# Retiming the last fox key pair, the MLA rope-key copies and the memory square sums across ScalarE, VectorE and GpSimd

A Trainium2 kernel in raw Bass, reviewed for correctness before it was run.

## The reference

~~~python
import jax, jax.numpy as jnp
from jax import lax
import numpy as np
D_MODEL = 1024
BATCH = 1
SEQ = 512
DEPTH = 1
DEC_BATCH = 1
DEC_SEQ = 64
PAST_LEN = 256
CHUNK = 64
Q_BLOCK = 128
N_MEM = 256
FOX_HEADS = 8
FOX_HEAD_DIM = 64
FOX_WIDTH = FOX_HEADS * FOX_HEAD_DIM
MLA_HEADS = 8
MLA_NOPE_DIM = 64
MLA_ROPE_DIM = 32
MLA_V_DIM = 64
MLA_WIDTH = MLA_HEADS * MLA_V_DIM
MLA_Q_RANK = 384
MLA_KV_RANK = 256
MIX_WIDTH = FOX_WIDTH + MLA_WIDTH
MEM_HEADS = 4
MEM_HEAD_DIM = 128
MEM_WIDTH = MEM_HEADS * MEM_HEAD_DIM
D_FF = -(-8 * D_MODEL // (3 * 256)) * 256
ROPE_THETA = 10000.0
RMS_EPS = 1e-6
FORGET_BIAS_INIT = 3.0
FOX_SCALE = FOX_HEAD_DIM ** -0.5
MLA_SCALE = (MLA_NOPE_DIM + MLA_ROPE_DIM) ** -0.5
MEM_SCALE = MEM_HEAD_DIM ** -0.5
IN_SPLITS = (FOX_WIDTH, FOX_WIDTH, FOX_WIDTH, FOX_HEADS, MLA_Q_RANK, MLA_KV_RANK, MLA_ROPE_DIM)
IN_WIDTH = 3 * FOX_WIDTH + FOX_HEADS + MLA_Q_RANK + MLA_KV_RANK + MLA_ROPE_DIM
kernel_name = "hybrid_fox_mla_streaming_step"
def rms_norm(x, g):
    xf = x.astype(jnp.float32)
    y = xf * lax.rsqrt(jnp.mean(xf * xf, axis=-1, keepdims=True) + RMS_EPS)
    return (y * g.astype(jnp.float32)).astype(x.dtype)
def rope_tables(pos):
    half = MLA_ROPE_DIM // 2
    inv = ROPE_THETA ** (-jnp.arange(half, dtype=jnp.float32) / half)
    ang = pos.astype(jnp.float32)[:, None] * inv[None, :]
    return jnp.cos(ang), jnp.sin(ang)
def apply_rope(x, cos, sin):
    xf = x.astype(jnp.float32)
    x1, x2 = jnp.split(xf, 2, axis=-1)
    return jnp.concatenate([x1 * cos - x2 * sin, x2 * cos + x1 * sin], axis=-1).astype(x.dtype)
def attend(q, k, v, q_pos, k_pos, scale, unit, q_bias=None, k_bias=None):
    s = jnp.einsum("bqhd,bkhd->bhqk", q, k).astype(jnp.float32) * scale
    if q_bias is not None:
        s = s + jnp.swapaxes(q_bias, 1, 2)[..., :, None] - jnp.swapaxes(k_bias, 1, 2)[..., None, :]
    visible = (k_pos[None, :] // unit) <= (q_pos[:, None] // unit)
    s = jnp.where(visible, s, -jnp.inf)
    p = jax.nn.softmax(s, axis=-1).astype(v.dtype)
    return jnp.einsum("bhqk,bkhd->bqhd", p, v)
def attend_blocks(q, k, v, q_pos, k_pos, scale, unit, q_bias=None, k_bias=None):
    B, T, H, dk = q.shape
    nb = T // Q_BLOCK
    qb = jnp.swapaxes(q.reshape(B, nb, Q_BLOCK, H, dk), 0, 1)
    pb = q_pos.reshape(nb, Q_BLOCK)
    if q_bias is None:
        out = lax.map(lambda a: attend(a[0], k, v, a[1], k_pos, scale, unit), (qb, pb))
    else:
        bb = jnp.swapaxes(q_bias.reshape(B, nb, Q_BLOCK, H), 0, 1)
        out = lax.map(lambda a: attend(a[0], k, v, a[1], k_pos, scale, unit, a[2], k_bias), (qb, pb, bb))
    return jnp.swapaxes(out, 0, 1).reshape(B, T, H, v.shape[-1])
def project_mixers(h, pos, w_in, b_f, g_cq, w_uq, g_ckv):
    B, T, _ = h.shape
    z = h @ w_in
    offs = np.cumsum(IN_SPLITS)[:-1].tolist()
    q_f, k_f, v_f, f_logit, c_q, c_kv, k_r = jnp.split(z, offs, axis=-1)
    fox_q = q_f.reshape(B, T, FOX_HEADS, FOX_HEAD_DIM)
    fox_k = k_f.reshape(B, T, FOX_HEADS, FOX_HEAD_DIM)
    fox_v = v_f.reshape(B, T, FOX_HEADS, FOX_HEAD_DIM)
    logf = jax.nn.log_sigmoid((f_logit + b_f).astype(jnp.float32))
    cos, sin = rope_tables(pos)
    q_m = (rms_norm(c_q, g_cq) @ w_uq).reshape(B, T, MLA_HEADS, MLA_NOPE_DIM + MLA_ROPE_DIM)
    q_nope, q_rope = jnp.split(q_m, [MLA_NOPE_DIM], axis=-1)
    mla_q = jnp.concatenate([q_nope, apply_rope(q_rope, cos[:, None, :], sin[:, None, :])], axis=-1)
    ckv = rms_norm(c_kv, g_ckv)
    kr = apply_rope(k_r, cos, sin)
    return fox_q, fox_k, fox_v, logf, mla_q, ckv, kr
def mla_keys_values(ckv, kr, w_ukv):
    B, S, _ = ckv.shape
    kv = (ckv @ w_ukv).reshape(B, S, MLA_HEADS, MLA_NOPE_DIM + MLA_V_DIM)
    k_nope, v = jnp.split(kv, [MLA_NOPE_DIM], axis=-1)
    k = jnp.concatenate([k_nope, jnp.broadcast_to(kr[:, :, None, :], (B, S, MLA_HEADS, MLA_ROPE_DIM))], axis=-1)
    return k, v
def memory_kv(mem, g_mem_src, w_mk, w_mv):
    B, M, _ = mem.shape
    m = rms_norm(mem, g_mem_src)
    return ((m @ w_mk).reshape(B, M, MEM_HEADS, MEM_HEAD_DIM),
            (m @ w_mv).reshape(B, M, MEM_HEADS, MEM_HEAD_DIM))
def trunk_layer(x, pos, mem_k, mem_v, past, w):
    (g_mix, w_in, b_f, g_cq, w_uq, g_ckv, w_ukv, g_fox_out, g_mla_out, w_o,
     g_mem, w_mq, w_mo, g_ffn, w_gate, w_up, w_down) = w
    B, T, _ = x.shape
    h = rms_norm(x, g_mix)
    fox_q, fox_k, fox_v, logf, mla_q, ckv, kr = project_mixers(h, pos, w_in, b_f, g_cq, w_uq, g_ckv)
    if past is None:
        cum = jnp.cumsum(logf, axis=1)
        fox_o = attend_blocks(fox_q, fox_k, fox_v, pos, pos, FOX_SCALE, 1, cum, cum)
        mk, mv = mla_keys_values(ckv, kr, w_ukv)
        mla_o = attend_blocks(mla_q, mk, mv, pos, pos, MLA_SCALE, CHUNK)
    else:
        c_fk, c_fv, c_lf, c_ckv, c_kr = past
        P = c_fk.shape[1]
        k_pos = jnp.arange(P + T, dtype=jnp.int32)
        cum = jnp.cumsum(jnp.concatenate([c_lf.astype(jnp.float32), logf], axis=1), axis=1)
        fox_o = attend(fox_q, jnp.concatenate([c_fk, fox_k], axis=1), jnp.concatenate([c_fv, fox_v], axis=1),
                       pos, k_pos, FOX_SCALE, 1, cum[:, P:], cum)
        mk, mv = mla_keys_values(jnp.concatenate([c_ckv, ckv], axis=1), jnp.concatenate([c_kr, kr], axis=1), w_ukv)
        mla_o = attend(mla_q, mk, mv, pos, k_pos, MLA_SCALE, CHUNK)
    mixed = jnp.concatenate([rms_norm(fox_o.reshape(B, T, FOX_WIDTH), g_fox_out),
                             rms_norm(mla_o.reshape(B, T, MLA_WIDTH), g_mla_out)], axis=-1)
    x = x + mixed @ w_o
    q = (rms_norm(x, g_mem) @ w_mq).reshape(B, T, MEM_HEADS, MEM_HEAD_DIM)
    s = jnp.einsum("bqhd,bmhd->bhqm", q, mem_k).astype(jnp.float32) * MEM_SCALE
    p = jax.nn.softmax(s, axis=-1).astype(mem_v.dtype)
    o = jnp.einsum("bhqm,bmhd->bqhd", p, mem_v).reshape(B, T, MEM_WIDTH)
    x = x + o @ w_mo
    hf = rms_norm(x, g_ffn)
    x = x + (jax.nn.silu(hf @ w_gate) * (hf @ w_up)) @ w_down
    return x, (fox_k, fox_v, logf, ckv, kr)
def setup_inputs(seed: int = 0) -> dict:
    key = jax.random.key(seed)
    ks = iter(jax.random.split(key, 40))
    f32 = jnp.float32
    def nrm(shape, scale=1.0):
        return jax.random.normal(next(ks), shape, f32) * scale
    def gain(n):
        return 1.0 + nrm((DEPTH, n), 0.02)
    L = DEPTH
    return {
        "x_prompt": nrm((BATCH, SEQ, D_MODEL)),
        "x_sample": nrm((DEC_BATCH, DEC_SEQ, D_MODEL)),
        "mem_prompt": nrm((BATCH, N_MEM, D_MODEL)),
        "cache_fox_k": nrm((L, DEC_BATCH, PAST_LEN, FOX_HEADS, FOX_HEAD_DIM)),
        "cache_fox_v": nrm((L, DEC_BATCH, PAST_LEN, FOX_HEADS, FOX_HEAD_DIM)),
        "cache_fox_logf": jax.nn.log_sigmoid(FORGET_BIAS_INIT + nrm((L, DEC_BATCH, PAST_LEN, FOX_HEADS))),
        "cache_mla_ckv": nrm((L, DEC_BATCH, PAST_LEN, MLA_KV_RANK)),
        "cache_mla_kr": nrm((L, DEC_BATCH, PAST_LEN, MLA_ROPE_DIM)),
        "cache_mem_k": nrm((L, DEC_BATCH, N_MEM, MEM_HEADS, MEM_HEAD_DIM)),
        "cache_mem_v": nrm((L, DEC_BATCH, N_MEM, MEM_HEADS, MEM_HEAD_DIM)),
        "g_mix": gain(D_MODEL),
        "w_in": nrm((L, D_MODEL, IN_WIDTH), D_MODEL ** -0.5),
        "b_f": FORGET_BIAS_INIT + nrm((L, FOX_HEADS), 0.1),
        "g_cq": gain(MLA_Q_RANK),
        "w_uq": nrm((L, MLA_Q_RANK, MLA_HEADS * (MLA_NOPE_DIM + MLA_ROPE_DIM)), MLA_Q_RANK ** -0.5),
        "g_ckv": gain(MLA_KV_RANK),
        "w_ukv": nrm((L, MLA_KV_RANK, MLA_HEADS * (MLA_NOPE_DIM + MLA_V_DIM)), MLA_KV_RANK ** -0.5),
        "g_fox_out": gain(FOX_WIDTH),
        "g_mla_out": gain(MLA_WIDTH),
        "w_o": nrm((L, MIX_WIDTH, D_MODEL), MIX_WIDTH ** -0.5),
        "g_mem_src": gain(D_MODEL),
        "w_mk": nrm((L, D_MODEL, MEM_WIDTH), D_MODEL ** -0.5),
        "w_mv": nrm((L, D_MODEL, MEM_WIDTH), D_MODEL ** -0.5),
        "g_mem": gain(D_MODEL),
        "w_mq": nrm((L, D_MODEL, MEM_WIDTH), D_MODEL ** -0.5),
        "w_mo": nrm((L, MEM_WIDTH, D_MODEL), MEM_WIDTH ** -0.5),
        "g_ffn": gain(D_MODEL),
        "w_gate": nrm((L, D_MODEL, D_FF), D_MODEL ** -0.5),
        "w_up": nrm((L, D_MODEL, D_FF), D_MODEL ** -0.5),
        "w_down": nrm((L, D_FF, D_MODEL), D_FF ** -0.5),
        "g_final": 1.0 + nrm((D_MODEL,), 0.02),
    }
def reference(x_prompt, x_sample, mem_prompt, cache_fox_k, cache_fox_v, cache_fox_logf,
              cache_mla_ckv, cache_mla_kr, cache_mem_k, cache_mem_v,
              g_mix, w_in, b_f, g_cq, w_uq, g_ckv, w_ukv, g_fox_out, g_mla_out, w_o,
              g_mem_src, w_mk, w_mv, g_mem, w_mq, w_mo, g_ffn, w_gate, w_up, w_down, g_final):
    t_p = x_prompt.shape[1]
    t_s = x_sample.shape[1]
    past_len = cache_fox_k.shape[2]
    pos_p = jnp.arange(t_p, dtype=jnp.int32)
    pos_s = past_len + jnp.arange(t_s, dtype=jnp.int32)
    xp, xs = x_prompt, x_sample
    rows_p, rows_s, mem_p = [], [], []
    for l in range(DEPTH):
        w = (g_mix[l], w_in[l], b_f[l], g_cq[l], w_uq[l], g_ckv[l], w_ukv[l], g_fox_out[l], g_mla_out[l], w_o[l],
             g_mem[l], w_mq[l], w_mo[l], g_ffn[l], w_gate[l], w_up[l], w_down[l])
        mk_p, mv_p = memory_kv(mem_prompt, g_mem_src[l], w_mk[l], w_mv[l])
        xp, rp = trunk_layer(xp, pos_p, mk_p, mv_p, None, w)
        past = (cache_fox_k[l], cache_fox_v[l], cache_fox_logf[l], cache_mla_ckv[l], cache_mla_kr[l])
        xs, rs = trunk_layer(xs, pos_s, cache_mem_k[l], cache_mem_v[l], past, w)
        rows_p.append(rp)
        rows_s.append(rs)
        mem_p.append((mk_p, mv_p))
    y_prompt = rms_norm(xp, g_final)
    y_sample = rms_norm(xs, g_final)
    p_fox_k = jnp.stack([r[0] for r in rows_p])
    p_fox_v = jnp.stack([r[1] for r in rows_p])
    p_fox_logf = jnp.stack([r[2] for r in rows_p])
    p_mla_ckv = jnp.stack([r[3] for r in rows_p])
    p_mla_kr = jnp.stack([r[4] for r in rows_p])
    p_mem_k = jnp.stack([m[0] for m in mem_p])
    p_mem_v = jnp.stack([m[1] for m in mem_p])
    s_fox_k = jnp.stack([r[0] for r in rows_s])
    s_fox_v = jnp.stack([r[1] for r in rows_s])
    s_fox_logf = jnp.stack([r[2] for r in rows_s])
    s_mla_ckv = jnp.stack([r[3] for r in rows_s])
    s_mla_kr = jnp.stack([r[4] for r in rows_s])
    return (y_prompt, y_sample, p_fox_k, p_fox_v, p_fox_logf, p_mla_ckv, p_mla_kr, p_mem_k, p_mem_v,
            s_fox_k, s_fox_v, s_fox_logf, s_mla_ckv, s_mla_kr)
_drawn_inputs = setup_inputs
def setup_inputs(seed=0):
    import zlib
    import numpy as np
    out = dict(_drawn_inputs(seed))
    spreads = {}
    factors = {'g_cq': 5.288,
     'g_ckv': 3.034,
     'g_fox_out': 5.478,
     'g_mla_out': 5.395,
     'g_mem_src': 2.948,
     'g_mem': 8.0,
     'g_ffn': 5.029,
     'g_final': 7.551,
     'cache_mla_ckv': 8.0,
     'cache_mla_kr': 4.365}
    for name, (base, spread) in spreads.items():
        noise = np.random.default_rng([zlib.crc32(name.encode()), seed]).standard_normal(out[name].shape)
        drawn = base * np.exp(spread * noise) if base else spread * noise
        out[name] = __import__('jax').numpy.asarray(drawn.astype(out[name].dtype))
    for name, factor in factors.items():
        out[name] = (out[name] * factor).astype(out[name].dtype)
    return out
~~~

## The kernel before

This version passed the check below.

Parts that the change does not touch are left out, as marked.

~~~python
from contextlib import ExitStack
import numpy as np
import concourse.bass as bass
from concourse import mybir
F32 = mybir.dt.float32
F32R = mybir.dt.float32r
BF16 = mybir.dt.bfloat16
ALU = mybir.AluOpType
ACT = mybir.ActivationFunctionType
AX = mybir.AxisListType.X
D = 1024
TP, TS = 512, 64
T = TP + TS
HT = T // 2
PAST = 256
NK = TP + PAST + TS
HK = NK // 2
H, HD = 8, 64
QR, KVR, RD = 384, 256, 32
NM, MH, MD = 256, 4, 128
FF = 2816
KT = D // 128
FT = FF // 128
TT = 5
WB = 1024
FOX_SCALE = HD ** -0.5
MLA_SCALE = (HD + RD) ** -0.5
MEM_SCALE = MD ** -0.5
EPS = 1e-6
BIG = 3.0e38
MASKED = -1.0e30
B_G, B_CQ2, B_CKV, B_V, B_QK = 0, 4, 5, 7, 11
B_UQ = (19, 21, 22, 24)
B_KV = (20, 23)
B_WOF, B_MK, B_WOM, B_MV, B_MQ = (25, 26, 28, 30), (27, 29, 31, 33), (32, 34, 36, 38), (35, 37, 39, 41), (40, 42, 43, 44)
B_MO = 45
B_FRONT = 49
BLOCK_COLS = [768 if b < 4 or b in B_UQ else 1024 for b in range(B_FRONT)]
BLOCK_AT = [sum(BLOCK_COLS[:b]) for b in range(B_FRONT + 1)]
DOWN_K = (8, 8, 6)
TICKS = 80
LAST = 96
QK_AT = (1, 3, 5, 7, 10, 12, 15, 17, 20, 22)
UQ_AT = (25, 34, 38, 48, 50, 56, 64, 70)
KP_AT = (30, 40, 54, 60)
V_AT = ((27, 32, 33, 42, 43, 44, 45), (52, 53, 58, 62, 63, 66, 67))
RB_AT = (23, 28, 36, 46, 68, 74, 80, 86)
FC_AT = 59
FR_AT = 72
WO_AT = (76, 78, 82, 84, 88, 90, 92, 94)
CHUNKS = sorted([t + k for t in UQ_AT + KP_AT + RB_AT + WO_AT + (FR_AT,) for k in (0, 1)]
# ... lines 52 to 55 left out
FILLER_END = {14: QK_AT[1], 15: QK_AT[3], 16: QK_AT[5], 17: QK_AT[7], 18: QK_AT[9], 19: UQ_AT[1] + 1, 20: V_AT[0][6], 21: UQ_AT[3] + 1, 22: UQ_AT[5] + 1, 23: V_AT[1][6],
              24: UQ_AT[7] + 1, 25: WO_AT[1] + 1, 26: WO_AT[3] + 1, 28: WO_AT[5] + 1, 30: WO_AT[7] + 1}
G_MIX, G_CQ, G_CKV, G_OUT, G_MEM, G_FFN, G_FIN, G_SRC, G_BF = 0, 8, 11, 13, 21, 29, 37, 45, 53
C_GAIN, C_ID, C_TABQ, C_TABK, C_MASK = 0, 64, 192, 192 + T, 192 + 2 * T
C_END = C_MASK + 256
S_EPS, S_RCM, S_RC2, S_T10, S_F10, S_NMAX, S_SUM, S_RI, S_COL, S_RCC, S_MCOL, S_MRC = (
    0, 1, 6, 11, 21, 31, 36, (56, 80), 66, 71, 76, 78)
S_LSD, S_LRC = S_SUM, S_SUM + 10
def tok(tt):
    return 128 if tt < 4 else TS
def build(nc, i_, o_, cum_dram):
# ... lines 67 to 187 left out
    with ExitStack() as ctx:
        ps = ctx.enter_context(nc.psum_tensor("ps", [128, 8, 512], F32))
        flat = ps[:, :, :].rearrange("p a b -> p (a b)")
        def sem(name):
            return ctx.enter_context(nc.semaphore(name))
# ... lines 193 to 198 left out
        def f(ap):
            return ap.bitcast(F32)
        def need(eng, s, value, i=0, per=0):
            if isinstance(i, int):
                if value + per * i > 0:
# ... lines 204 to 265 left out
        PAIR_QK = (3, 0, 1, 2, 3, 0, 1, 2)
        PAIR_WOM = (3, 0, 1, 3, 0, 1, 3, 0)
        PAIR_MQ = (3, 0, 2, 2)
        PAIR_MO = (2, 1, 0, 3, 2, 1, 0, 3)
        P_AT = (0, 128, 384, 768, 1280)
# ... lines 271 to 283 left out
        T_OF = {0: 2, 1: 3, 2: 1, 3: 4}
        t_hi = [th[0][:, :, :], th[1][:, :, :], th[2][:, :, :], hhi[:, 0:4, x_high]]
        t_lo = [tl[0][:, :, :], tl[1][:, :, :], tl[2][:, :, :], hlo[:, 0:4, x_high]]
        W_X = [(t[:, 0:4, x_low], l[:, 0:4, x_low]) for t, l in ((hhi, hlo),)] + [(hhi[:, 4:8, x_low], hlo[:, 4:8, x_low])] \
            + [(t_hi[n], t_lo[n]) for n in range(4)] + [(hhi[:, 4:8, x_high], hlo[:, 4:8, x_high])]
        W_T = {2: 17, 3: 18, 4: 19, 5: 20}
        NW = FT - 2
        DOWN = [(m, c) for c in range(3) for m in range(2)] + [(m, c) for m in range(2, KT) for c in range(3)]
        DOWN_W = [128 * DOWN_K[c] for m, c in DOWN]
        V_S, V_G1, V_U2, V_U3, V_L2, V_L3, V_UH, V_U4, V_L4, V_U1, V_G2, V_GR, V_L6, V_HID = 1, 5, 6, 7, 8, 9, 10, 11, 12, 13, 14, 15, 16, 17
        V_OVER = {V_G1: 1, V_U2: 2, V_U3: 3, V_UH: 4, V_U4: 5, V_U1: 6, V_G2: 7, V_GR: 8, V_HID: 9}
        V_0, V_N = 8, 17
        V_LAST = V_0 + V_N * (NW - 1)
        W_FREE = {1: V_G2, 2: V_U2, 3: V_U3, 4: V_U4, 5: V_U1}
        W_SUM = {2: 1, 3: 3, 4: 0, 6: 2}
        W_LOW = {2: V_L2, 3: V_L3, 4: V_L4, 6: V_L6}
        W_POOL = {0: 1, 1: 2, 5: 3}
        W_BANK = (0, 1, 2, 3, 4, 5, 1)
# ... lines 302 to 362 left out
        def _(pe):
# ... lines 364 to 388 left out
            for b in range(4):
                for kk in range(2):
# ... lines 391 to 393 left out
                    elif k == 1 or kk == 0:
                        pe.wait_ge(f_lo, b + 1)
                    pe.wait_ge(s_hlo, k + 1)
                    for m, pair in enumerate((2, 0, 1)):
# ... lines 398 to 404 left out
            def full(b, pair):
                pe.wait_ge(f_lo, b + 1)
                wide(pair, KT, lambda k: [front(b, lo, KT, 128)[:, k, :] for lo in (0, 1)], x1).then_inc(f_used[b % 3], 1)
            full(B_CQ2, 3)
# ... lines 409 to 427 left out
            for c in range(4):
                b = B_V + c
                pe.wait_ge(f_lo, b + 1)
                for kk in range(2):
                    k = 2 * c + kk
# ... lines 433 to 456 left out
            def scores(s):
# ... lines 458 to 464 left out
                elif u == 0 and c >= H:
                    m = c - H
                    pe.wait_ge(s_uqlo, m + 1)
                    pe.wait_ge(s_fev, nth(KP_AT[m // 2] + 1) + 1)
                    if m < 4:
# ... lines 470 to 546 left out
            def filler(s):
                if s + 1 in QK_AT:
                    i = QK_AT.index(s + 1)
                    bank = filler_bank(nth(s + 1))
                    pe.wait_ge(f_lo, B_QK + 3 + i // 2 + 1)
                    head_part(i, bank, 0)
                if s not in CHUNKS:
                    return
                n = nth(s)
                if s in QK_AT:
                    head_part(QK_AT.index(s), 6 + n % 2, 4).then_inc(s_fdone, 1)
                    return
                bank = filler_bank(n)
                for h, at in enumerate(UQ_AT):
                    if s in (at, at + 1):
                        half, b = s - at, B_UQ[h // 2]
                        if half == 0:
                            pe.wait_ge(f_lo, b + 1)
                        c = slice(half * HT, half * HT + HT)
                        for k in range(3):
                            mm = product(ps[:, bank, 0:HT], [front(b, lo, 6, 128)[:, 3 * (h % 2) + k, :] for lo in (0, 1)],
                                         [t[:, k, c] for t in (cqhi, cqlo)], k == 0, k == 2)
                for p, at in enumerate(KP_AT):
                    if s in (at, at + 1):
                        half, b, a = s - at, B_KV[p // 2], 128 * (p % 2)
                        pe.wait_ge(f_lo, b + 1)
                        pe.wait_ge(s_kvlo, 2)
                        for k in range(2):
                            mm = product(ps[:, bank, 0:HK], [front(b, lo, 2, 512)[:, k, a:a + 128] for lo in (0, 1)],
                                         [keys_of(t[:, k, :], half) for t in (ckvhi, ckvlo)], k == 0, k == 1)
                for g, ats in enumerate(V_AT):
                    if s in ats:
                        b, t_ = B_KV[g], ats.index(s)
                        pe.wait_ge(f_lo, b + 1)
                        rows = 128 if t_ < 6 else TS
                        for k in range(2):
# ... lines 583 to 585 left out
                for p, at in enumerate(RB_AT):
                    if s == at:
                        pe.wait_ge(s_rb, p + 1)
                        for tt in range(4):
                            mm = nc.tensor.transpose(ps[:, bank, 128 * tt:128 * tt + 128],
# ... lines 591 to 601 left out
                for m, at in enumerate(WO_AT):
                    if s in (at, at + 1):
                        half, b = s - at, B_WOF[m // 2]
                        pe.wait_ge(f_lo, b + 1)
                        pe.wait_ge(s_olo, 4)
                        c = slice(half * HT, half * HT + HT)
# ... lines 608 to 611 left out
            def memory_keys(m):
                b = B_MK[m]
                pe.wait_ge(f_lo, b + 1)
                for k in range(KT):
                    mm = product(ps[:, m, 0:NM], [front(b, lo, KT, 128)[:, k, :] for lo in (0, 1)],
                                 [t[:, k, :] for t in (memh, meml)], k == 0, k == KT - 1)
                mm.then_inc(f_used[b % 3], 1)
            for s in range(LAST):
# ... lines 620 to 632 left out
                elif s == 87:
                    pe.wait_ge(s_mmacc, 3)
                    pe.wait_ge(s_o, H)
                    columns(4, msq[:, 0, :], 2).then_inc(n_col, 1)
                elif s == 90:
                    pe.wait_ge(n_rc, 2)
# ... lines 639 to 651 left out
            def mixed(m):
                b = B_WOM[m // 2]
                pe.wait_ge(f_lo, b + 1)
                if m == 0:
                    pe.wait_ge(s_fev, len(CHUNKS))
# ... lines 657 to 665 left out
            def memory_values(c):
                b = B_MV[c]
                pe.wait_ge(f_lo, b + 1)
                if c == 0:
                    pe.wait_ge(n_rs, 3)
# ... lines 671 to 683 left out
            def query(m, k0, k1, wait_k=None):
                b = B_MQ[m]
                if k0 == 0:
                    pe.wait_ge(f_lo, b + 1)
                for k in range(k0, k1):
                    if wait_k is not None:
# ... lines 690 to 752 left out
            QUERY_AT = {0: (2, 0, 1), 1: (2, 1, 2), 2: (2, 2, 3), 3: (2, 3, 4), 4: (2, 4, 5), 5: (2, 5, 6), 6: (2, 6, 8),
# ... lines 754 to 767 left out
            def memout(m, k0=0, k1=4):
                b, pair = B_MO + m // 2, PAIR_MO[m]
                if k0 == 0:
                    pe.wait_ge(f_lo, b + 1)
                    if m == 0:
                        pe.wait_ge(s_mqev, 4)
# ... lines 774 to 896 left out
        def _(act):
# ... lines 898 to 997 left out
            def expo(s):
                c, u = s // 5, s % 5
                n, w = tok(u), cols(u)
                act.wait_ge(s_mx, s + 1)
                need(act, s_tr, s - 4)
                if u == 0 and c % 2 == 0 and c >= 4:
                    act.wait_ge(s_ri, c // 2 - 1)
# ... lines 1005 to 1017 left out
            def high(j):
                act.wait_ge(s_fev, nth(RB_AT[j] + 1) + 1)
                activation(hhi[:, j, :], out_of(j), scale=gains[:, G_OUT + j:G_OUT + j + 1]).then_inc(s_ohi, 1)
                if j == 0:
                    act.wait_ge(x_qlo, H)
                    act.wait_ge(x_qdup, H)
                    activation(sqacc[:, 0:T], out_of(j), ACT.Square).then_inc(s_osq, 1)
                elif j == 4:
                    act.wait_ge(s_fdone, nth(FC_AT) + 1)
                    activation(sqacc[:, 0:T], out_of(j), ACT.Square).then_inc(s_osq, 1)
                else:
                    if j == 1:
                        act.wait_ge(x_klo, H)
                        act.wait_ge(x_kdup, H)
                        act.wait_ge(s_kst[3], 16)
                    need(act, s_oacc, j - 2 if j < 4 else j - 3)
                    activation(tmp2[:, j % 2, :], out_of(j), ACT.Square).then_inc(s_osq, 1)
            HIGH_AT = (26, 31, 41, 51, 71, 77, 83, 89)
            QUERY_HI_AT = {1: 2, 2: 3, 9: 4, 10: 5, 19: 6, 20: 7}
            KEY_HI_AT = {5: 2, 6: 3, 14: 4, 15: 5, 25: 6, 28: 7}
            SPLIT_AT = {2: 16, 4: 17, 8: 18, 13: 19, 18: 20, 23: 21, 36: 22, 46: 23, 52: 24, 59: 25, 68: 26, 74: 27, 82: 28, 86: 29,
                        87: 30, 92: 31, 93: 32}
            for s in range(LAST + 1):
                if 3 <= s < TICKS + 3 and s % 2 == 1:
                    turned_act(s - 3)
                if s - 1 in CHUNKS:
                    n = nth(s - 1)
                    bank = 6 + n % 2
                    for p, at in enumerate(KP_AT):
                        if s - 1 in (at, at + 1):
                            half = s - 1 - at
                            act.wait_ge(s_fdone, n + 1)
                            if half == 0:
                                for r in (2 * p % 4, 2 * p % 4 + 1):
                                    act.wait_ge(s_qk, (5 * r + 25) if p < 2 else (5 * H + 5 * r + 5))
                            for e in range(2):
                                activation(keys_of(k1[2 * p % 4 + e][0:64, :], half), ps[64 * e:64 * e + 64, bank, 0:HK])\
                                    .then_inc(s_khi, 1)
                for h, at in enumerate(UQ_AT):
                    if s == at + 2:
                        act.wait_ge(s_fev, nth(at + 1) + 1)
# ... lines 1059 to 1061 left out
                if s in QUERY_HI_AT:
                    query_hi(QUERY_HI_AT[s])
                if s in KEY_HI_AT:
                    key_hi(KEY_HI_AT[s])
                if s in HIGH_AT:
                    high(HIGH_AT.index(s))
                if s in SPLIT_AT:
                    split(SPLIT_AT[s])
                if s == FC_AT + 3:
                    act.wait_ge(s_fev, nth(FC_AT) + 1)
                    deviation(small[:, S_COL:S_COL + 5], small[:, S_COL:S_COL + 5], 512).then_inc(s_lsd, 1)
                if s == 70:
                    act.wait_ge(s_mem, 32)
                if s == 88:
                    act.wait_ge(n_col, 2)
                    deviation(small[:, S_MCOL:S_MCOL + 2], ps[:, 4, 0:2], D).then_inc(n_sd, 1)
                if s == 94:
                    act.wait_ge(n_col, 3)
                    deviation(small[:, S_COL:S_COL + 5], ps[:, 4, 0:5], 512).then_inc(n_sd, 1)
                if s in (71, 73):
                    k = 4 * (s // 2 - 35)
                    act.wait_ge(s_qk, 70)
                    activation(msq[:, k:k + 4, :].rearrange("p a b -> p (a b)"), memf[:, k:k + 4, :].rearrange("p a b -> p (a b)"),
                               ACT.Square).then_inc(s_mmact, 1)
                if 74 <= s < 82:
                    k = s - 74
                    activation(memh[:, k, :], memf[:, k, :], scale=gains[:, G_SRC + k:G_SRC + k + 1]).then_inc(s_mmact, 1)
            def memory_key_hi(m):
                act.wait_ge(s_mkev, m + 1)
                act.wait_ge(s_memc, 16)
                activation(kmh[:, m, :], kmf[:, m, :]).then_inc(s_mkhi, 1)
            split(33)
            split(34)
            memory_key_hi(0)
            memory_key_hi(1)
            for m in range(8):
                act.wait_ge(r_x, m + 1)
                if m == 0:
                    activation(sqacc[:, 0:T], xa[:, 0, :], ACT.Square).then_inc(r_sq, 1)
                else:
                    need(act, r_acc, m - 2)
                    activation(two(PAIR_WOM[m]), halves(xa[:, m, :]), ACT.Square).then_inc(r_sq, 1)
                if m < 4:
# ... lines 1105 to 1132 left out
            for s in range(5 * MH + 5):
# ... lines 1134 to 1140 left out
                if s < 5 * MH:
                    n = tok(u)
                    act.wait_ge(m_mx, s + 1)
                    need(act, m_tr, s - 4)
                    at = S_SUM + 10 * (h % 2) + 2 * u
                    activation(mprobs[0:n, u, :], ps[0:n, 2 + s % 2, 0:256], ACT.Exp,
# ... lines 1147 to 1253 left out
            G_END = 4 + 7 * NW
# ... lines 1255 to 1305 left out
        def _(dve):
# ... lines 1307 to 1315 left out
            def add_square(j):
                dve.wait_ge(s_sq, j + 1)
                need(dve, s_acc, j - 1)
                v.tensor_tensor(sqacc[:, 0:T], sqacc[:, 0:T], tmp2[:, j % 2, :], ALU.add).then_inc(s_acc, 1)
            dve.wait_ge(z_hi, 1)
            v.tensor_tensor(wlo[:, 0, 0:384], wraw[:, 0, 0:384], f(whi[:, 0, 0:384]), ALU.subtract).then_inc(z_lo, 1)
# ... lines 1322 to 1337 left out
            def cq_add(j):
                dve.wait_ge(s_cqsq, j + 1)
                need(dve, s_cqacc, j - 1)
                v.tensor_tensor(sq2[:, 0:T], sq2[:, 0:T], tmp2[:, j - 1, :], ALU.add).then_inc(s_cqacc, 1)
            cq_low(0, 0)
            cq_low(1, 1)
# ... lines 1344 to 1361 left out
            dve.wait_ge(s_f, 1)
            v.tensor_scalar(za, za, gains[0:8, G_BF:G_BF + 1], None, ALU.add).then_inc(s_kr, 1)
            dve.wait_ge(s_kr, 1)
            v.tensor_tensor(ta, two(2)[64:96], halves(tabk[64:96, :]), ALU.mult).then_inc(s_krt, 1)
# ... lines 1366 to 1368 left out
            dve.wait_ge(s_krt, 2)
            v.tensor_tensor(halves(krf[64:96, 0:T]), ta, tb, ALU.add).then_inc(s_kr, 1)
            v.tensor_tensor(halves(krf[96:128, 0:T]), ta, tb, ALU.add).then_inc(s_kr, 1)
            dve.wait_ge(s_f, 2)
            v.tensor_scalar(za, za, 0.0, None, ALU.min).then_inc(s_f, 1)
            dve.wait_ge(s_kvsq, 2)
            v.tensor_tensor(sqacc[:, 0:T], sqacc[:, 0:T], tmp2[:, 0, :], ALU.add).then_inc(s_kvacc, 1)
            dve.wait_ge(s_ccol, 1)
            dve.wait_ge(s_rc2, 1)
# ... lines 1378 to 1429 left out
            def key_dup(c):
                if c < 2:
                    dve.wait_ge(s_qkev, 2)
                else:
                    dve.wait_ge(s_fev, nth(QK_AT[4 * (c // 2) - 3]) + 1)
                    dve.wait_ge(s_qk, max(5 * c - 15, 1))
                dve.wait_ge(s_pk, 16 * (c // 2 + 1))
                v.tensor_copy(k1[c % 4][half_b(c), :], kt[half_a(c), :]).then_inc(x_kdup, 1)
# ... lines 1438 to 1453 left out
            def maxima(s):
# ... lines 1455 to 1458 left out
                nmax = small[0:n, S_NMAX + u:S_NMAX + u + 1]
                v.tensor_reduce(nmax, ps[0:n, s % 2, 0:w], AX, ALU.max, negate=True).then_inc(s_mx, 1)
            def turned_dve(s):
                c, u = s // 5, s % 5
# ... lines 1463 to 1472 left out
            def evicted(s):
# ... lines 1474 to 1476 left out
                if s in QK_AT:
# ... lines 1478 to 1484 left out
                    else:
# ... lines 1486 to 1488 left out
                        v.tensor_tensor(kt[:, c], ps[:, bank, 0:HT], rstd[:, c], ALU.mult).then_inc(s_fev, 1)
                for h, at in enumerate(UQ_AT):
                    if s in (at, at + 1):
                        half = s - at
# ... lines 1493 to 1495 left out
                        v.tensor_tensor(qf[h % 4][:, c], ps[:, bank, 0:HT], tabq[:, c], ALU.mult).then_inc(s_fev, 1)
                for p, at in enumerate(KP_AT):
                    if s in (at, at + 1):
                        half = s - at
# ... lines 1500 to 1504 left out
                        mm.then_inc(s_fev, 1)
                for g, ats in enumerate(V_AT):
                    if s in ats:
                        t = ats.index(s)
                        rows = 128 if t < 6 else TS
                        dve.wait_ge(s_pv, 2 * g + 2)
                        v.tensor_copy(va[0:rows, g, t, :, :], ps[0:rows, bank, 0:256].rearrange("p (h e) -> p h e", h=4))\
                            .then_inc(s_fev, 1)
                for p, at in enumerate(RB_AT):
                    if s in (at, at + 1):
                        c = slice(0, TP) if s == at else slice(TP, T)
# ... lines 1516 to 1520 left out
                if s in (FR_AT, FR_AT + 1):
                    c = slice(0, TP) if s == FR_AT else slice(TP, T)
                    v.tensor_copy(rstd[:, c], ps[:, bank, 0:c.stop - c.start]).then_inc(s_fev, 1)
                for m, at in enumerate(WO_AT):
                    if s in (at, at + 1):
                        half = s - at
                        c = slice(half * HT, half * HT + HT)
                        if s == at:
                            dve.wait_ge(s_x[m], 32)
                            if m == 0:
                                dve.wait_ge(s_fev, nth(FR_AT + 1) + 1)
                        v.tensor_tensor(evt[:, c], ps[:, bank, 0:HT], rstd[:, c], ALU.mult).then_inc(s_fev, 1)
                        dve.wait_ge(s_fev, n + 1)
                        v.tensor_tensor(xa[:, m, c], xa[:, m, c], evt[:, c], ALU.add).then_inc(s_xa1, 1)
            def memory_key(m):
                used(dve, B_MK[m])
                v.tensor_tensor(kmf[:, m, 0:NM], ps[:, m, 0:NM], rmem[:, :], ALU.mult).then_inc(s_mkev, 1)
            LOW_AT = (27, 32, 42, 52, 72, 78, 84, 90)
            QUERY_DUP_AT = {1: 2, 2: 3, 9: 4, 10: 5, 19: 6, 20: 7}
            MEMORY_LO_AT = (75, 76, 77, 80, 81, 82, 83, 84)
            KEY_DUP_AT = {5: 2, 6: 3, 14: 4, 15: 5, 25: 6, 28: 7}
            for s in range(LAST + 1):
                if s < TICKS:
                    maxima(s)
                if s - 1 in CHUNKS:
                    evicted(s - 1)
                if 3 <= s < TICKS + 3 and s % 2 == 0:
                    turned_dve(s - 3)
                if 14 <= s <= 84 and s % 10 == 4:
                    joined(s // 10 - 1)
                if s % 10 == 0 and 10 <= s <= 80:
                    p = s // 10 - 1
                    dve.wait_ge(s_ex, 10 * p + 10)
                    need(dve, s_rb, p - 1)
                    at = S_SUM + 10 * (p % 2)
                    v.reciprocal(small[:, S_RI[p % 2]:S_RI[p % 2] + 10], small[:, at:at + 10]).then_inc(s_ri, 1)
                if s in QUERY_DUP_AT:
                    query_dup(QUERY_DUP_AT[s])
                if s in KEY_DUP_AT:
                    key_dup(KEY_DUP_AT[s])
                if s in LOW_AT:
                    j = LOW_AT.index(s)
                    dve.wait_ge(s_ohi, j + 1)
                    dve.wait_ge(s_osq, j + 1)
                    v.scalar_tensor_tensor(hlo[:, j, :], out_of(j), gain(G_OUT, j), f(hhi[:, j, :]),
                                           ALU.mult, ALU.subtract).then_inc(s_olo, 1)
                if s == FC_AT + 5:
                    dve.wait_ge(s_lsd, 2)
                    v.reciprocal(small[:, S_RCC:S_RCC + 5], small[:, S_COL:S_COL + 5]).then_inc(s_frc, 1)
                if s == 89:
                    dve.wait_ge(n_sd, 2)
                    v.reciprocal(small[:, S_MRC:S_MRC + 2], small[:, S_MCOL:S_MCOL + 2]).then_inc(n_rc, 1)
                if s == 91:
                    dve.wait_ge(n_row, 2)
                    v.tensor_copy(rmem[:, :], ps[:, 5, 0:NM]).then_inc(n_rs, 1)
                if s in (92, 93):
                    dve.wait_ge(n_rs, 2)
                    memory_key(s - 92)
                if s == 95:
                    dve.wait_ge(n_sd, 3)
                    v.reciprocal(small[:, S_RCC:S_RCC + 5], small[:, S_COL:S_COL + 5]).then_inc(n_rc, 1)
                if s in MEMORY_LO_AT:
                    k = MEMORY_LO_AT.index(s)
                    dve.wait_ge(s_mmact, 2 + k + 1)
                    v.scalar_tensor_tensor(meml[:, k, :], memf[:, k, :], gain(G_SRC, k), f(memh[:, k, :]),
                                           ALU.mult, ALU.subtract).then_inc(s_mmlo, 1)
            dve.wait_ge(n_row, 3)
            dve.wait_ge(s_xa1, 16)
            v.tensor_copy(rstd[:, :], rows2(4)).then_inc(n_rs, 1)
            memory_key(2)
            dve.wait_ge(n_rs, 3)
            def low2(m):
                dve.wait_ge(r_hi, m + 1)
                v.scalar_tensor_tensor(hlo[:, m, :], xa[:, m, :], gain(G_MEM, m), f(hhi[:, m, :]),
                                       ALU.mult, ALU.subtract).then_inc(r_lo, 1)
            def square_sum(m, at, count, source=None):
                dve.wait_ge(r_sq, at + m + 1)
                need(dve, r_acc, count + m - 1)
                v.tensor_tensor(halves(sqacc[:, 0:T]), halves(sqacc[:, 0:T]), source or halves(tmp2[:, m % 2, :]), ALU.add)\
                    .then_inc(r_acc, 1)
            for m in range(8):
# ... lines 1602 to 1608 left out
                dve.wait_ge(s_wmt, m + 1)
                v.tensor_tensor(halves(xa[:, m, :]), halves(xa[:, m, :]), two(PAIR_WOM[m]), ALU.add).then_inc(r_x, 1)
                if m == 1:
                    memory_key(3)
# ... lines 1613 to 1636 left out
            for s in range(5 * MH + 6):
                h, u = s // 5, s % 5
                if s < 5 * MH:
                    n = tok(u)
                    dve.wait_ge(m_qk, s + 1)
                    need(dve, m_ex, s - 4)
                    v.tensor_reduce(small[0:n, S_NMAX + u:S_NMAX + u + 1], ps[0:n, 2 + s % 2, 0:256], AX, ALU.max, negate=True)\
                        .then_inc(m_mx, 1)
                if 3 <= s < 5 * MH + 3 and s % 2 == 0:
# ... lines 1646 to 1671 left out
            for m in range(8):
                if m % 2:
                    used(dve, B_MO + m // 2)
                else:
                    dve.wait_ge(s_gdone, 7 + m // 2)
                v.tensor_tensor(halves(xb[:, m, :]), two(PAIR_MO[m]), halves(xa[:, m, :]), ALU.add).then_inc(r_x, 1)
                if m >= 1:
                    low3(m - 1)
# ... lines 1680 to 1700 left out
            def weight_sums(p):
# ... lines 1702 to 1707 left out
                if p != (0, None):
                    reach(dve, w_vec, V_0 - V_N, V_N, p)
                    reach(dve, w_copy, -2, 3, p)
                    a21 = p_a21
                v.tensor_tensor(first_sum(p), a21, a22, ALU.add).then_inc(w_vec, 1)
                sums_done(dve, 0, p)
                v.tensor_tensor(ss[:, 1, :], first_sum(p), a11, ALU.subtract).then_inc(w_vec, 1)
# ... lines 1715 to 1751 left out
            def gate_low(p, q):
                reach(dve, w_copy, 2, 3, q)
                reach(dve, g_used, 4 + 2, 7, q)
                reach(dve, w_vec, V_0 - V_N, V_N, p)
                v.tensor_tensor(gt[:, x_low], ps[:, 1, 0:HT], pp[:, 0, :], ALU.add).then_inc(w_vec, 1)
            def second(p, q):
                reach(dve, g_used, 4 + 3, 7, q)
                v.tensor_tensor(pp[:, 1, :], ps[:, 2, 0:HT], pp[:, 0, :], ALU.add).then_inc(w_vec, 1)
            def third(p, q):
                reach(dve, g_used, 4 + 4, 7, q)
                own(p, V_U2)
                v.tensor_tensor(pp[:, 2, :], ps[:, 3, 0:HT], pp[:, 1, :], ALU.add).then_inc(w_vec, 1)
            def up_high(p, q):
                reach(dve, g_used, 4 + 5, 7, q)
                own(p, V_U3)
                v.tensor_tensor(ut[:, x_high], ps[:, 4, 0:HT], pp[:, 2, :], ALU.add).then_inc(w_vec, 1)
                v.tensor_tensor(gt[:, x_high], ps[:, 4, 0:HT], pp[:, 1, :], ALU.add).then_inc(w_vec, 1)
            def up_low(p, q):
                reach(dve, g_used, 4 + 6, 7, q)
                v.tensor_tensor(ut[:, x_low], ps[:, 5, 0:HT], pp[:, 2, :], ALU.add).then_inc(w_vec, 1)
            def hidden(p, q):
                reach(dve, g_used, 4 + 7, 7, q)
                own(p, V_U4)
                v.tensor_tensor(gt[:, x_high], ps[:, 1, 0:HT], gt[:, x_high], ALU.add).then_inc(w_vec, 1)
                own(p, V_G2)
                v.tensor_tensor(gt, gt, rstd[:, :], ALU.mult).then_inc(w_vec, 1)
# ... lines 1778 to 1815 left out
            def residual(m, count, cols, src, scale):
                v.tensor_tensor(scale(ut[:, cols]), src, scale(rstd[:, cols]), ALU.mult).then_inc(s_dsc, 1)
                dve.wait_ge(s_dsc, count + 1)
                v.tensor_tensor(xb[:, m, cols], xb[:, m, cols], ut[:, cols], ALU.add).then_inc(r_x, 1)
            def squares(count, cols):
                dve.wait_ge(r_x, 16 + count + 1)
                dve.wait_ge(r_sq, 16 + count + 1)
                dve.wait_ge(s_init, 3)
                need(dve, r_acc, 14 + count)
                v.tensor_tensor(sqacc[:, cols], sqacc[:, cols], tmp2[:, 0, cols], ALU.add).then_inc(r_acc, 1)
            for m in range(KT - 1):
                dve.wait_ge(g_used, 4 + 7 * NW + (5 + m if m < 2 else 3 * m + 3))
# ... lines 1828 to 1852 left out
        def _(pool):
            g = nc.gpsimd
            def rest(b):
                n = BLOCK_COLS[b]
                pool.wait_ge(f_hi, b + 1)
                g.tensor_tensor(wlo[:, b % 3, 0:n], wraw[:, b % 2, 0:n], f(whi[:, b % 3, 0:n]), ALU.subtract).then_inc(f_lo, 1)
            pool.wait_ge(f_hi, 1)
            g.tensor_tensor(wlo[:, 0, 384:768], wraw[:, 0, 384:768], f(whi[:, 0, 384:768]), ALU.subtract).then_inc(f_lo, 1)
            for b in range(1, 11):
                rest(b)
                if 3 <= b < 7:
                    r = b - 3
                    pool.wait_ge(f_lo, b + 1)
                    g.memset(f(q2[r][half_b(r), :]), 1.0).then_inc(s_zero, 1)
                    pool.wait_ge(s_zero, 2 * r + 1)
                    g.memset(f(k2[r][half_b(r), :]), 0.0).then_inc(s_zero, 1)
                    pool.wait_ge(s_zero, 2 * r + 2)
                if b == 7:
                    pool.wait_ge(f_lo, b + 1)
                    pool.wait_ge(s_sq, KT)
                    pool.wait_ge(s_hlo, KT)
                    g.memset(probs[TS:128, P_AT[4]:P_AT[4] + 384], 0.0).then_inc(s_zero, 1)
                    pool.wait_ge(s_zero, 9)
            rest(11)
            for j in range(2):
                pool.wait_ge(s_kvhi, j + 1)
                pool.wait_ge(s_kvst, 16)
                g.tensor_tensor(ckvlo[:, j, :], ckvf[:, j, :], f(ckvhi[:, j, :]), ALU.subtract).then_inc(s_kvlo, 1)
                rest(12 + j)
            def query_lo(c):
                a = half_a(c)
                if c in (0, 2, 4, 6):
                    pool.wait_ge(f_lo, {0: 14, 2: 16, 4: 19, 6: 21}[c])
                pool.wait_ge(x_qhi, c + 1)
                g.tensor_tensor(q1[c % 4][half_b(c), :], qt[a, :], f(q1[c % 4][a, :]), ALU.subtract).then_inc(x_qlo, 1)
                pool.wait_ge(x_qlo, c + 1)
            def key_lo(c):
                a = half_a(c)
                if c in (0, 2, 4, 6):
                    pool.wait_ge(f_lo, {0: 15, 2: 18, 4: 20, 6: 22}[c])
                pool.wait_ge(x_khi, c + 1)
                g.tensor_tensor(k2[c % 4][a, :], kt[a, :], f(k1[c % 4][a, :]), ALU.subtract).then_inc(x_klo, 1)
                pool.wait_ge(x_klo, c + 1)
            query_lo(0)
            query_lo(1)
            rest(14)
            key_lo(0)
            key_lo(1)
            rest(15)
            REST_AT = {2: 16, 4: 17, 8: 18, 13: 19, 18: 20, 23: 21, 36: 22, 46: 23, 52: 24, 59: 25, 68: 26, 74: 27, 82: 28, 86: 29,
                       87: 30, 92: 31, 93: 32}
            HIGH_AT = (26, 31, 41, 51, 71, 77, 83, 89)
            QUERY_LO_AT = {1: 2, 2: 3, 9: 4, 10: 5, 19: 6, 20: 7}
            KEY_LO_AT = {5: 2, 6: 3, 14: 4, 15: 5, 25: 6, 28: 7}
            RB_BUILD = (12, 26, 31, 41, 51, 70, 76, 82)
            KR_AT = (27, 32, 37, 42)
            for s in range(LAST + 1):
                if s in RB_BUILD:
                    p = RB_BUILD.index(s)
                    pool.wait_ge(s_ri, p + 1)
                    if p > 0:
                        pool.wait_ge(s_fdone, nth(RB_AT[p - 1] + 1) + 1)
                    g.tensor_copy(rb[:, :, :, :], small[:, S_RI[p % 2]:S_RI[p % 2] + 10].rearrange("p (u h) -> p u h", h=2)
                                  .unsqueeze(3).to_broadcast([128, TT, 2, 64])).then_inc(s_rb, 1)
                if s in QUERY_LO_AT:
                    query_lo(QUERY_LO_AT[s])
                if s in KEY_LO_AT:
                    key_lo(KEY_LO_AT[s])
                if s in REST_AT:
                    rest(REST_AT[s])
                for h, at in enumerate(UQ_AT):
                    if s == at + 3:
                        pool.wait_ge(s_uqhi, h + 1)
                        g.tensor_tensor(q2[h % 4][:, :], qf[h % 4][:, :], f(q1[h % 4][:, :]), ALU.subtract).then_inc(s_uqlo, 1)
                if s in KR_AT:
                    r = KR_AT.index(s)
                    if r == 0:
                        pool.wait_ge(s_kr, 4)
                    pool.wait_ge(s_qk, 5 * r + 25)
                    if r >= 2:
                        pool.wait_ge(s_uqlo, r)
                    else:
                        pool.wait_ge(s_rb, {0: 2, 1: 3}[r])
                    g.tensor_copy(k1[r][64:128, :], krf[64:128, :]).then_inc(s_krc, 1)
                    pool.wait_ge(s_krc, 2 * r + 1)
                    g.tensor_tensor(k2[r][64:128, :], krf[64:128, :], f(k1[r][64:128, :]), ALU.subtract).then_inc(s_krc, 1)
                    pool.wait_ge(s_krc, 2 * r + 2)
                if s - 1 in HIGH_AT and s not in (HIGH_AT[0] + 1, HIGH_AT[4] + 1):
                    j = HIGH_AT.index(s - 1)
                    pool.wait_ge(s_osq, j + 1)
                    need(pool, s_oacc, j - 1 if j < 4 else j - 2)
                    g.tensor_tensor(sqacc[:, 0:T], sqacc[:, 0:T], tmp2[:, j % 2, :], ALU.add).then_inc(s_oacc, 1)
                if s == 75:
                    pool.wait_ge(s_mmact, 2)
                    for k, n in enumerate((4, 2, 1)):
                        need(pool, s_mmacc, k)
                        g.tensor_tensor(msq[:, 0:n, :], msq[:, 0:n, :], msq[:, n:2 * n, :], ALU.add).then_inc(s_mmacc, 1)
            def memory_key_lo(m):
                pool.wait_ge(s_mkhi, m + 1)
                pool.wait_ge(s_mkst, 16)
                g.tensor_tensor(kml[:, m, :], kmf[:, m, :], f(kmh[:, m, :]), ALU.subtract).then_inc(s_mklo, 1)
            for b in range(33, 39):
                rest(b)
            memory_key_lo(0)
            memory_key_lo(1)
            rest(39)
            rest(40)
            memory_key_lo(2)
            memory_key_lo(3)
            rest(41)
            rest(42)
            for b in range(43, 49):
                rest(b)
            def remainder(c):
                pool.wait_ge(g_hi, c + 1)
# ... lines 1968 to 2002 left out
        def _(sp):
            def load(b):
                need(sp, f_lo, b - 1)
                n = BLOCK_COLS[b]
                sp.dma_start(wraw[:, b % 2, 0:n], i_["w_front"][:, BLOCK_AT[b]:BLOCK_AT[b] + n]).then_inc(f_load[b % 2], 16)
# ... lines 2008 to 2121 left out
            def ff_load(c, src):
                sp.dma_start(wraw[:, c % 2, 0:src.shape[1]], src).then_inc(g_load[c % 2], 16)
            sp.wait_ge(f_lo, B_FRONT)
            ff_load(0, i_["w_ff"][:, 0:WB])
            ff_load(1, i_["w_ff"][:, WB:2 * WB])
# ... lines 2127 to 2265 left out
OUTS = dict(y=(128, KT * T), fox_k=(128, 4 * T), fox_v=(128, TT * 512), logf=(H, T), ckv=(128, 2 * T), kr=(RD, T),
            mem_k=(128, MH * NM), mem_v=(128, 2 * 512))
def kernel(x_prompt, x_sample, mem_prompt, cache_fox_k, cache_fox_v, cache_fox_logf, cache_mla_ckv, cache_mla_kr,
# ... lines 2269 to 2276 left out
    i_ = {k: nc.dram_tensor(k, a.shape, F32, kind="ExternalInput").ap() for k, a in ins.items()}
    o_ = {k: nc.dram_tensor("out_" + k, shape, F32, kind="ExternalOutput").ap() for k, shape in OUTS.items()}
    cum = nc.dram_tensor("gate_sums", (H, 3, NK), F32, kind="Internal").ap()
# ... lines 2280 to 2283 left out
~~~

## The change

The change shortens the attention phase by moving work between steps and engines. Fox key 6 is split as soon as the last key projection is evicted, and the duplicate of key 7 is made earlier. The first rope-key copy on GpSimd moves to step 30. The memory squares run at steps 70 and 71 on ScalarE, their three-level sum moves from GpSimd to VectorE at steps 72, 73 and 76, and weight block 27 is split one step earlier.

~~~diff
--- before.py
+++ after.py
@@ -1033,10 +1033,10 @@
                     need(act, s_oacc, j - 2 if j < 4 else j - 3)
                     activation(tmp2[:, j % 2, :], out_of(j), ACT.Square).then_inc(s_osq, 1)
             HIGH_AT = (26, 31, 41, 51, 71, 77, 83, 89)
             QUERY_HI_AT = {1: 2, 2: 3, 9: 4, 10: 5, 19: 6, 20: 7}
-            KEY_HI_AT = {5: 2, 6: 3, 14: 4, 15: 5, 25: 6, 28: 7}
-            SPLIT_AT = {2: 16, 4: 17, 8: 18, 13: 19, 18: 20, 23: 21, 36: 22, 46: 23, 52: 24, 59: 25, 68: 26, 74: 27, 82: 28, 86: 29,
+            KEY_HI_AT = {5: 2, 6: 3, 14: 4, 15: 5, 23: 6, 28: 7}
+            SPLIT_AT = {2: 16, 4: 17, 8: 18, 13: 19, 18: 20, 23: 21, 36: 22, 46: 23, 52: 24, 59: 25, 68: 26, 73: 27, 82: 28, 86: 29,
                         87: 30, 92: 31, 93: 32}
             for s in range(LAST + 1):
                 if 3 <= s < TICKS + 3 and s % 2 == 1:
                     turned_act(s - 3)
@@ -1077,10 +1077,10 @@
                     deviation(small[:, S_MCOL:S_MCOL + 2], ps[:, 4, 0:2], D).then_inc(n_sd, 1)
                 if s == 94:
                     act.wait_ge(n_col, 3)
                     deviation(small[:, S_COL:S_COL + 5], ps[:, 4, 0:5], 512).then_inc(n_sd, 1)
-                if s in (71, 73):
-                    k = 4 * (s // 2 - 35)
+                if s in (70, 71):
+                    k = 4 * (s - 70)
                     act.wait_ge(s_qk, 70)
                     activation(msq[:, k:k + 4, :].rearrange("p a b -> p (a b)"), memf[:, k:k + 4, :].rearrange("p a b -> p (a b)"),
                                ACT.Square).then_inc(s_mmact, 1)
                 if 74 <= s < 82:
@@ -1537,9 +1537,9 @@
                 v.tensor_tensor(kmf[:, m, 0:NM], ps[:, m, 0:NM], rmem[:, :], ALU.mult).then_inc(s_mkev, 1)
             LOW_AT = (27, 32, 42, 52, 72, 78, 84, 90)
             QUERY_DUP_AT = {1: 2, 2: 3, 9: 4, 10: 5, 19: 6, 20: 7}
             MEMORY_LO_AT = (75, 76, 77, 80, 81, 82, 83, 84)
-            KEY_DUP_AT = {5: 2, 6: 3, 14: 4, 15: 5, 25: 6, 28: 7}
+            KEY_DUP_AT = {5: 2, 6: 3, 14: 4, 15: 5, 23: 6, 26: 7}
             for s in range(LAST + 1):
                 if s < TICKS:
                     maxima(s)
                 if s - 1 in CHUNKS:
@@ -1578,8 +1578,14 @@
                     memory_key(s - 92)
                 if s == 95:
                     dve.wait_ge(n_sd, 3)
                     v.reciprocal(small[:, S_RCC:S_RCC + 5], small[:, S_COL:S_COL + 5]).then_inc(n_rc, 1)
+                if s in (72, 73, 76):
+                    k = (72, 73, 76).index(s)
+                    n = 4 >> k
+                    dve.wait_ge(s_mmact, 2)
+                    need(dve, s_mmacc, k)
+                    v.tensor_tensor(msq[:, 0:n, :], msq[:, 0:n, :], msq[:, n:2 * n, :], ALU.add).then_inc(s_mmacc, 1)
                 if s in MEMORY_LO_AT:
                     k = MEMORY_LO_AT.index(s)
                     dve.wait_ge(s_mmact, 2 + k + 1)
                     v.scalar_tensor_tensor(meml[:, k, :], memf[:, k, :], gain(G_SRC, k), f(memh[:, k, :]),
@@ -1888,9 +1894,9 @@
                 pool.wait_ge(x_qlo, c + 1)
             def key_lo(c):
                 a = half_a(c)
                 if c in (0, 2, 4, 6):
-                    pool.wait_ge(f_lo, {0: 15, 2: 18, 4: 20, 6: 22}[c])
+                    pool.wait_ge(f_lo, {0: 15, 2: 18, 4: 20, 6: 21}[c])
                 pool.wait_ge(x_khi, c + 1)
                 g.tensor_tensor(k2[c % 4][a, :], kt[a, :], f(k1[c % 4][a, :]), ALU.subtract).then_inc(x_klo, 1)
                 pool.wait_ge(x_klo, c + 1)
             query_lo(0)
@@ -1902,11 +1908,11 @@
             REST_AT = {2: 16, 4: 17, 8: 18, 13: 19, 18: 20, 23: 21, 36: 22, 46: 23, 52: 24, 59: 25, 68: 26, 74: 27, 82: 28, 86: 29,
                        87: 30, 92: 31, 93: 32}
             HIGH_AT = (26, 31, 41, 51, 71, 77, 83, 89)
             QUERY_LO_AT = {1: 2, 2: 3, 9: 4, 10: 5, 19: 6, 20: 7}
-            KEY_LO_AT = {5: 2, 6: 3, 14: 4, 15: 5, 25: 6, 28: 7}
+            KEY_LO_AT = {5: 2, 6: 3, 14: 4, 15: 5, 23: 6, 28: 7}
             RB_BUILD = (12, 26, 31, 41, 51, 70, 76, 82)
-            KR_AT = (27, 32, 37, 42)
+            KR_AT = (30, 32, 37, 42)
             for s in range(LAST + 1):
                 if s in RB_BUILD:
                     p = RB_BUILD.index(s)
                     pool.wait_ge(s_ri, p + 1)
@@ -1928,12 +1934,12 @@
                     r = KR_AT.index(s)
                     if r == 0:
                         pool.wait_ge(s_kr, 4)
                     pool.wait_ge(s_qk, 5 * r + 25)
-                    if r >= 2:
-                        pool.wait_ge(s_uqlo, r)
+                    if r == 1:
+                        pool.wait_ge(s_rb, 3)
                     else:
-                        pool.wait_ge(s_rb, {0: 2, 1: 3}[r])
+                        pool.wait_ge(s_uqlo, max(r, 1))
                     g.tensor_copy(k1[r][64:128, :], krf[64:128, :]).then_inc(s_krc, 1)
                     pool.wait_ge(s_krc, 2 * r + 1)
                     g.tensor_tensor(k2[r][64:128, :], krf[64:128, :], f(k1[r][64:128, :]), ALU.subtract).then_inc(s_krc, 1)
                     pool.wait_ge(s_krc, 2 * r + 2)
@@ -1941,13 +1947,8 @@
                     j = HIGH_AT.index(s - 1)
                     pool.wait_ge(s_osq, j + 1)
                     need(pool, s_oacc, j - 1 if j < 4 else j - 2)
                     g.tensor_tensor(sqacc[:, 0:T], sqacc[:, 0:T], tmp2[:, j % 2, :], ALU.add).then_inc(s_oacc, 1)
-                if s == 75:
-                    pool.wait_ge(s_mmact, 2)
-                    for k, n in enumerate((4, 2, 1)):
-                        need(pool, s_mmacc, k)
-                        g.tensor_tensor(msq[:, 0:n, :], msq[:, 0:n, :], msq[:, n:2 * n, :], ALU.add).then_inc(s_mmacc, 1)
             def memory_key_lo(m):
                 pool.wait_ge(s_mkhi, m + 1)
                 pool.wait_ge(s_mkst, 16)
                 g.tensor_tensor(kml[:, m, :], kmf[:, m, :], f(kmh[:, m, :]), ALU.subtract).then_inc(s_mklo, 1)
~~~

## The check

The check is the build for the chip, then a run in the instruction-level simulator with its race detector on. The run must end, and the outputs must be finite and agree with the reference within bounds. The ways it can end:

A. it passes
B. a data race: two accesses to the same memory (SBUF, PSUM or DRAM) that nothing orders, a PSUM bank conflict among them
C. a semaphore race: a wait that different increments can meet, or an increment or clear that is not ordered with a wait and can change what the wait sees
D. deadlock or hang: instructions wait on each other for ever, whether the build finds the cycle, the simulator stops, or the run times out
E. NaN or inf turns up in an output or on the way
F. wrong values: finite, but they differ from the reference by more than the check allows
G. a read of memory that was never written or still holds another tile's data, or an access out of bounds
H. the build refuses the kernel: no space, an operand or instruction that the hardware rules do not allow, or a check of the builder such as low-precision accumulation
I. the chip stops the program with an error

## The review, before the run

**Memory squares.** ScalarE writes `msq` at 70 and 71, after `act.wait_ge(s_mem, 32)`, which stands earlier in iteration 70, and after `s_qk >= 70`. That count means `scores(0..69)`, so heads c <= 13 are finished.
- VectorE waits `s_mmact >= 2`. ScalarE alone increments it, squares first, and `memh` follows only from 74. So 2 means both halves are written.
- The sums use n = 4, 2, 1. `need(dve, s_mmacc, k)` gives no wait, then 1, then 2.
- `s_mmacc` now has one incrementing engine and reaches 3. PE waits for 3 at step 87, and the Pool copy of the loop is gone, so nothing is counted twice.
- Cycle check: ScalarE through 71 needs VectorE maxima up to 71. VectorE blocks only late in 72, after `maxima(72)`. No cycle.
- The allocation of `msq` is not shown. If its second half shared storage last used by the step-71 UQ filler, the old position (73) came after ScalarE's `s_fev` wait at 72 and the new one does not. The explicit `s_qk` wait suggests the aliasing is with finished q/k buffers.

**Split 27 at 73.** It reuses `whi[0]` from block 24, whose last use is `UQ_AT[7] + 1` = 71. Other splits follow their last use by one step (36 after 35, 46 after 45), so two steps are enough. Pool `rest(27)` stays at 74 behind `f_hi`.

**Key 6 at 23.** VectorE runs `evicted(22)` before `key_dup(6)` in the same iteration. `QK_AT[9]` is 22, so the `s_fev` target is met.
- The `k1[2]` reuse needs `s_qk >= 15`, which holds long before.
- On Pool, `key_lo(6)` now precedes `rest(21)`, because KEY_LO is tested before REST. Leaving `f_lo >= 22` would have deadlocked. The new 21 matches `rest(20)` at 18.
- ScalarE also tests KEY_HI before SPLIT, so the two orders agree.
- Remaining doubt: `s_pk >= 64` comes from SP. If that DMA were queued behind `load(23)`, which needs `f_lo >= 22`, there would be a cycle. Its natural place is after keys 4 and 5 (step 15), ahead of `load(23)`.

**Key 7 duplicate at 26.** `s_qk >= 20` covers c = 3's use of `k1[3]`. VectorE writes `half_b` while ScalarE later writes `half_a`, so they are disjoint.

**Rope keys.** `KR_AT[0]` is now 30. The preceding Pool operation is `q2[0]` at 28, and `max(r, 1)` waits for it. For r = 1 the predecessor is the `rb` build at 31, which is `s_rb` 3. For r = 2 and 3, `s_uqlo` 2 and 3 are unchanged.
- The `q2[0]` write at 28 used to come after this block's `s_qk >= 25`. It still waits `s_uqhi >= 1`. ScalarE issues that at step 27, after earlier `expo` steps that required maxima, hence scores beyond 24. So c = 4's readers are covered.
- The consumer is at score step 40, well after 30. ScalarE writes `k1[0][0:64]` nearby, on other partitions.

**Least trusted place.** Every partial-partition Pool operation used to follow a wait for its predecessor. `key_lo(7)` at 28 followed the KR copy, which waits for its own completion. Now it follows `rest(21)` and the `rb` build at 26, and c = 7 has no `f_lo` or `s_rb` wait.
- The Trainium skill's "GPSIMD Engine Reference" says consecutive Pool instructions are no barrier between the Q7 cores, so this must be closed by data.
- `key_lo(7)` reads `kt` and `k1[3]` and writes `k2[3]`. The earlier two write `wlo[0]` and `rb`. There is no overlap.
- Consumers wait directly. PE uses `f_lo` for block 21 and `s_rb` for the RB filler, SP's reload uses `f_lo`, and VectorE's overwrite of `S_RI` uses `need(dve, s_rb, p - 1)`.
- None of the visible code takes `x_klo >= 8` as proof that `rb` or `rest(21)` is finished.

Shapes, dtypes and numerics: the same additions in the same order on another engine. No PSUM access moves to another bank.

Chances: A 68, B 12, C 5, D 9, E 1, F 2, G 1, H 1, I 1.

Forecast: A

## The result

The version failed with a data race.

~~~text
RaceCondition: Serialization hazard (Pool instruction with Q7 core 4 reading SBUF partitions 64-79 then Pool instruction with Q7 core 0 reading SBUF partitions 64-79): the earlier instruction is Pool instruction #55 and engine Pool is only synchronized with Pool instructions through #53 when the current instruction issues; two Q7 cores both reading, or both writing, the same 16 SBUF partitions at the same time can corrupt data and hang the Pool engine (seen on trn2 hardware). Make the Pool engine wait for the earlier instruction's completion before it issues the current one.
Earlier instruction:
I-8587 :  PL TensorCopy wait:S[s_fdone]>=12 out=[dt.float32@rb_66_set:[[640, 128], [1, 640]]] in=[dt.float32@small_56_set+80:[[96, 128], [1, 10], [0, 64]]]  update:S[s_rb]++1
Current instruction:
I-8589 :  PL TensorTensor wait:S[x_khi]>=8 out=[dt.float32r@k23_101_set+53248:[[832, 64], [1, 832]]] in=[dt.float32@kt_113_set+53248:[[832, 64], [1, 832]], dt.float32@k13_100_set+53248:[[832, 64], [1, 832]]] op=AluOpType.subtract  update:S[x_klo]++1
~~~

## The repair

A later version passed the same check. Against the failing version:

~~~diff
--- before.py
+++ after.py
@@ -1888,19 +1888,21 @@
             def query_lo(c):
                 a = half_a(c)
                 if c in (0, 2, 4, 6):
                     pool.wait_ge(f_lo, {0: 14, 2: 16, 4: 19, 6: 21}[c])
                 pool.wait_ge(x_qhi, c + 1)
                 g.tensor_tensor(q1[c % 4][half_b(c), :], qt[a, :], f(q1[c % 4][a, :]), ALU.subtract).then_inc(x_qlo, 1)
                 pool.wait_ge(x_qlo, c + 1)
             def key_lo(c):
                 a = half_a(c)
-                if c in (0, 2, 4, 6):
+                if c == 7:
+                    pool.wait_ge(s_rb, 2)
+                elif c % 2 == 0:
                     pool.wait_ge(f_lo, {0: 15, 2: 18, 4: 20, 6: 21}[c])
                 pool.wait_ge(x_khi, c + 1)
                 g.tensor_tensor(k2[c % 4][a, :], kt[a, :], f(k1[c % 4][a, :]), ALU.subtract).then_inc(x_klo, 1)
                 pool.wait_ge(x_klo, c + 1)
             query_lo(0)
             query_lo(1)
             rest(14)
             key_lo(0)
             key_lo(1)
~~~

## Why

**The fault.** `key_lo(7)` issues on GpSimd with no proof that the Pool instruction before it has finished. The body of `key_lo` waits for a full-width predecessor only `if c in (0, 2, 4, 6)`. For odd c the only wait before its subtract is on `x_khi`, so something earlier must already have brought Pool up to date.

**Before the change.** In Pool program order:
- step 23: `rest(21)`.
- step 25: `key_lo(6)`, behind `f_lo >= 22`, then its own `x_klo` wait.
- step 26: the `rb` build for p = 1.
- step 27: the rope-key copy for r = 0, behind `s_rb >= 2`, with `s_krc` waits after each of its two instructions.
- step 28: `key_lo(7)`, with everything ahead of it complete.

**After the change.** `KR_AT = (30, 32, 37, 42)` moves the copy, and its `s_rb >= 2` wait is replaced by `s_uqlo >= 1`. `KEY_LO_AT` puts key 6 at 23, where the loop tests it before `REST_AT`. The order becomes:
- step 23: `key_lo(6)`, ending in its `x_klo` wait, then `rest(21)`.
- step 26: the `rb` build.
- step 28: `key_lo(7)`, tested before the UQ remainder of the same step.

Two Pool instructions now stand between the last wait on Pool's own work and `key_lo(7)`.

**Matching the message.**
- The earlier instruction reads `small` at offset 80, which is `S_RI[1]`, and waits `s_fdone >= 12`. `RB_AT[0] + 1` is 24. The visible chunks up to 24 are the ten of `QK_AT`, then 23 and 24, so `nth(24) + 1` is 12. This is p = 1.
- The current instruction waits `x_khi >= 8`, so c = 7.
- Pool is "only synchronized with Pool instructions through #53" and the `rb` copy is #55. With `key_lo(6)` as #53 and `rest(21)` as #54, the spacing agrees with the order above.

**Why disjoint tensors do not help.** The `rb` copy covers partitions 0–127, so core 4 serves 64–79. `key_lo(7)` starts at partition 64 (offset 53248 = 64 × 832), and the message has core 0 serving 64–79. Core 0 may finish its share of the copy and start `key_lo(7)` while core 4 is still reading the same 16 partitions. The hazard that the message names is two cores both reading, or both writing, the same partitions at the same time, whatever tensors those hold.

**The repair.** The line that cures it is `pool.wait_ge(s_rb, 2)` under `if c == 7:`. In the visible code only the `rb` builds raise `s_rb`, and p = 1 brings it to 2, so the wait proves the step-26 copy complete. It also covers `rest(21)`: by the Trainium skill's "GPSIMD Engine Reference" a core starts an instruction only after finishing its share of the one before. The wait cannot deadlock by itself, since the awaited copy precedes it in Pool's own order. This is real ordering that the chip also executes. Rewriting the other condition as `elif c % 2 == 0` leaves the even keys as they were.

A wait on `f_lo >= 22` in that place would prove `rest(21)` complete but not the `rb` copy behind it, and would leave the reported pair open (not run). The moved square sums, the earlier split of block 27 and the earlier key duplicate are all still present in the version that passed.

## On a chip

It would put a chip at risk as well: the tool message says that two Q7 cores both reading, or both writing, the same 16 partitions at once can corrupt data and hang the Pool engine, and that this was seen on trn2 hardware. The skill's "GPSIMD Engine Reference" supports the missing order between cores; the harm itself rests on the message alone, and no chip run of this kernel is shown.

## The review in hindsight

The review reached the exact place. It wrote that `key_lo(7)` "follows `rest(21)` and the `rb` build at 26, and c = 7 has no `f_lo` or `s_rb` wait", called it the least trusted spot, and still forecast A with 12 for B.

The step that went wrong is "so this must be closed by data", followed by "There is no overlap". It assumed that only shared bytes can make two Pool instructions conflict, and did not ask which core serves which partitions when an operand starts at 64.

The visible code argues against that assumption. The old rope-key copy waited `s_rb`, yet it touches only `krf`, `k1` and `k2`, never `rb`. The prologue waits on `s_zero` between memsets of `q2` and `k2`. `key_lo` waits `f_lo` although it never touches `wlo`. No data dependence among the named tensors explains these waits, so they point to a rule about the engine that the moved copy had been satisfying for `key_lo(7)`.

## What to carry to other kernels

When a GpSimd instruction is moved, find every Pool instruction that relied on the waits it carried, and check which Pool instructions now stand between each and the last wait on Pool's own work. A wait that no data dependence explains should be treated as carrying such an order until it is shown not to.
